# A change to a kernel

A Trainium2 kernel in raw Bass. Each change is traced through the code before it is run; then its result is given, and at the end why.

## The inputs

From the reference program:

~~~python
D_MODEL = 1024
BATCH = 1
SEQ = 1024
DEPTH = 2
DEC_BATCH = 1
DEC_SEQ = 64
PAST_LEN = 1024
CHUNK = 64
D_MIX = D_MODEL
A_WIDTH = D_MIX // 2
A_BLOCKS = 8
A_BLOCK_W = A_WIDTH // A_BLOCKS
CONV_W = 4
LRU_C = 8.0
B_HEAD_DIM = 64
B_WIDTH = D_MIX // 4
B_HEADS = B_WIDTH // B_HEAD_DIM
IDX_HEADS = 8
IDX_DIM = 32
TOPK_MAX = 256
C_HALF = 32
C_HEAD_DIM = 2 * C_HALF
C_WIDTH = D_MIX // 4
C_HEADS = C_WIDTH // C_HEAD_DIM
Q_BLOCK = 128
EPS = 1e-6
IN_SIZES = (A_WIDTH, A_WIDTH, B_WIDTH, B_WIDTH, B_WIDTH, B_WIDTH, IDX_HEADS * IDX_DIM, IDX_DIM, IDX_HEADS,
            C_WIDTH, C_WIDTH, C_WIDTH, C_WIDTH)
D_IN = sum(IN_SIZES)
kernel_name = 'hybrid_rglru_dsa_diffattn_stream_step'
~~~

The reference program's inputs, by name, type and shape:

~~~text
x_prompt: float32 [1, 1024, 1024]
x_sample: float32 [1, 64, 1024]
cache_a_conv: float32 [2, 1, 3, 512]
state_a_h: float32 [2, 1, 512]
cache_b_k: float32 [2, 1, 1024, 4, 64]
cache_b_v: float32 [2, 1, 1024, 4, 64]
cache_b_kidx: float32 [2, 1, 1024, 32]
cache_c_k: float32 [2, 1, 1024, 4, 64]
cache_c_v: float32 [2, 1, 1024, 4, 64]
norm_pre: float32 [2, 1024]
norm_post: float32 [2, 1024]
w_in: float32 [2, 1024, 3368]
w_out: float32 [2, 1024, 1024]
a_conv_w: float32 [2, 4, 512]
a_conv_b: float32 [2, 512]
a_rg_w: float32 [2, 8, 64, 64]
a_rg_b: float32 [2, 512]
a_in_w: float32 [2, 8, 64, 64]
a_in_b: float32 [2, 512]
a_lambda: float32 [2, 512]
c_lam_q1: float32 [2, 32]
c_lam_k1: float32 [2, 32]
c_lam_q2: float32 [2, 32]
c_lam_k2: float32 [2, 32]
c_subln: float32 [2, 64]
~~~

## The kernel

This version passes the check below. Parts that the changes do not touch are left out, as marked.

~~~python
import concourse.bass as bass
from concourse import mybir
from contextlib import ExitStack
DEPTH = 2
P = 128
DM = 1024
KT = DM // P
NPR, NSA = 1024, 64
N = NPR + NSA
NT = 9
SAMPLE = NT - 1
PAST = 1024
AW = 512
AJ = AW // P
TAPS = 4
AXW = (TAPS - 1) + NPR + (TAPS - 1) + NSA
ACW = AXW - (TAPS - 1)
AS0 = NPR + TAPS - 1
HB, DB = 4, 64
HC, DC = 4, 64
CHALF = 32
HI, DI = 8, 32
TOPK = 256
EPS = 1e-6
LRU_C = 8.0
BW = 256
UW = 256
BANK = 512
LOWEST = -3.4028234663852886e38
MASKED = -1e30
UNITS = ["iq", "ik", "ax0", "ax1", "cq", "bq", "ag0", "ag1", "ck", "bk", "bv", "bg", "cg", "cv"]
RING = 2
C_CONVW, C_CONVB, C_RB, C_IB, C_LAM, C_BUF, C_H0 = 0, 16, 20, 24, 28, 32, 44
C_GPRE, C_INIT, C_LAMV, C_SUB = 48, 56, 58, 58 + 4 * CHALF
C_N = C_SUB + DC
def rows(t):
    return P if t < SAMPLE else NSA
def width(t):
    return P * (t + 1) if t < SAMPLE else PAST + NSA
def pieces(w):
    return [(c, min(BANK, w - c)) for c in range(0, w, BANK)]
def even_pieces(w):
    n = -(-w // BANK)
    return [(w // n * i, BANK * i, w // n) for i in range(n)]
TOKENS = [(0, 384), (384, 384), (768, 320)]
FBANKS = 4
GATE = [(0, 364), (364, 364), (728, 363)]
TMG = [(0, 2), (2, 4), (4, 6), (6, 8), (8, 9)]
GATES_AT = [3, 5, 7, 9]
ROOT_AT = 14
SCORED = [t for t in range(NT) if width(t) > TOPK]
SC0, _at = {}, 0
for _t in SCORED:
    SC0[_t] = _at
    _at += width(_t)
SCW = _at
IXW = SCW // 2 + N
ORDER = [7, SAMPLE, 6, 0, 1, 2, 3, 4, 5]
BITS = 31
SPLITS = [6, 2, BITS - 8]
SHARED = 10
ACT_TILES = [6, 7, SAMPLE]
DVE_TILES = [t for t in SCORED if t not in ACT_TILES]
ND = len(DVE_TILES)
NS = len(SCORED)
COUNTS_AT = [3, 4, 4, 5, 6, 6, 7, 8, 8, 9]
FIRST_PROJ = 3
QUOTA = {0: 3, 1: 3, 2: 3, 3: 3, 4: 2, 5: 2, 6: 1}
YTR = 2
LAST_ROWS = [("tm", "cv", 3), ("tm", "cv", 4)]
def units_of(t, kind):
    return 2 if (t, kind) == (SAMPLE, "B") else 4
ATT = [(t, kind, h) for t in ORDER for kind in "CB" for h in range(units_of(t, kind))]
NTH = [ORDER.index(t) for t, _, _ in ATT]
FIRST = [NTH.index(n) for n in range(NT)] + [len(ATT)]
FIRST_B = [FIRST[n] + 4 for n in range(NT)]
def maps_of(i):
    t, kind, _ = ATT[i]
    return 2 if kind == "C" and t != SAMPLE else 1
def last_map(n, kind):
    i = (FIRST_B[n] if kind == "C" else FIRST[n + 1]) - 1
    return ("qk", i, maps_of(i) - 1)
def proj_steps(t):
    return KT if t == SAMPLE else 2 * KT
def schedule():
    units = ATT
    steps = []
    waiting = []
    finish = []
    hold = [FIRST[ORDER.index(SAMPLE) + 1] + FIRST_PROJ]
    def qk(i):
        return [("qk", i, m) for m in range(maps_of(i))]
    def take(i, most):
        new = []
        while waiting and most and i >= hold[0]:
            n, q = waiting.pop(0)
            new.append(("proj", n, q))
            most -= 1
            if q == proj_steps(ORDER[n]) - 1:
                new.append(("square", n))
                finish.append(n)
                hold[0] = i + 2
        return new
    steps += qk(0) + LAST_ROWS
    for i, (t, kind, h) in enumerate(units):
        nk = -(-width(t) // P)
        groups = [("tr", i, g) for g in range(-(-nk // 4))]
        nxt = qk(i + 1) if i + 1 < len(units) else []
        rows_now = [("rows", finish.pop(0))] if finish else []
        quota = QUOTA.get(t, 0)
        pv = [("pv", i - 1)] if i else []
        steps += nxt[:1]
        if len(groups) == 1:
            steps += take(i, 1) + pv + rows_now + nxt[1:] + take(i, quota - 1) + groups
        else:
            steps += rows_now + nxt[1:] + take(i, 1) + groups[:1] + take(i, quota - 1) + pv + groups[1:]
        n = NTH[i]
        if i - FIRST[n] == YTR and n:
            steps.append(("ytr", n - 1))
            waiting += [(n - 1, q) for q in range(proj_steps(ORDER[n - 1]))]
    last = len(units)
    hold[0] = last
    steps.append(("pv", last - 1))
    steps += [("rows", n) for n in finish]
    while waiting:
        hold[0] = last
        new = take(last, 2 * KT)
        steps += new + ([("rows", new[-1][1])] if new[-1][0] == "square" else [])
    steps.append(("ytr", NT - 1))
    waiting += [(NT - 1, q) for q in range(proj_steps(ORDER[-1]))]
    hold[0] = last
    new = take(last, 2 * KT)
    steps += new + [("rows", NT - 1)]
    return steps
def front():
    def mm(u, s, p):
        return [("mm", u, s, p, k) for k in range(KT)]
    steps = [("xt", 0), ("xt", 1), ("xt", 2)] + mm("iq", 0, 0) + [("xt", 3)] + mm("iq", 1, 0)
# ... lines 139 to 142 left out
    def after_piece(done):
        new = []
        if done in GATES_AT:
            j = GATES_AT.index(done)
            new += [("ga", j, g, p) for g in range(2) for p in range(3)]
        if done == ROOT_AT:
            new.append(("root",))
        return new
# ... lines 151 to 180 left out
KPIECES = [(u, s, p) for u in ("ck", "bk") for s in range(2) for p in range(len(TOKENS))]
STAGE = 384
STEPS = schedule()
FRONT = front()
STACKED = [n for n in range(NT) if ORDER[n] != SAMPLE]
PAD_C_AT = [FIRST_B[n] if ORDER[n] != SAMPLE else FIRST[n] + 1 for n in range(NT - 1)] + [None]
MAPS = [s for s in STEPS if s[0] == "qk"]
SLOT = {k: n for n, k in enumerate(MAPS)}
RINGJOB = {k: n for n, k in enumerate([("fm",) + s[1:4] if s[0] == "mm" else s for s in FRONT + LAST_ROWS
                                       if s[0] in ("ga", "tm") or (s[0] == "mm" and s[4] == 0)])}
XJOB = {k: n for n, k in enumerate([s for s in FRONT if s[0] in ("xt", "iw", "iqs", "ix", "ixr")])}
UNIT_END = {u: ("fm", u, 1, 2) for u in UNITS[:10]} | {u: ("tm", u, len(TMG) - 1) for u in UNITS[10:]}
UNIT_END["ik"] = ("fm", "ik", 0, 1)
IKW = N // 4
TJOB = {k: n for n, k in enumerate([s for s in STEPS if s[0] in ("tr", "ytr")])}
def groups_of(i):
    return -(-(-(-width(ATT[i][0]) // P)) // 4)
def build(nc, x0, w_in, acst, gate_w, npost, w_out, ckT, kidxT, vcache,
          y, o_k, o_ik, o_v, o_conv, o_h):
    f32, bf16, i32, u16 = mybir.dt.float32, mybir.dt.bfloat16, mybir.dt.int32, mybir.dt.uint16
    ALU = mybir.AluOpType
    ACT = mybir.ActivationFunctionType
    X = mybir.AxisListType.X
    ctx = ExitStack()
    with ctx:
        f32r = mybir.dt.float32r
        room = [nc.sbuf_base]
        def region(name, cols):
            at = (room[0] + 31) // 32 * 32
            room[0] = at + 4 * cols
            return nc.alloc_sbuf_tensor_at(name, [P, cols], f32, offset=at), at
        def rounded(name, cols, at):
            return nc.alloc_sbuf_tensor_at(name, [P, cols], f32r, offset=at)
        def sb(name, cols, dt=f32):
            at = (room[0] + 31) // 32 * 32
            room[0] = at + cols * (2 if dt == bf16 else 4)
            return nc.alloc_sbuf_tensor_at(name, [P, cols], dt, offset=at)
# ... lines 218 to 243 left out
        qk = r_qk[:, :].rearrange("p (c n) -> p c n", c=8)
# ... lines 245 to 285 left out
        ex = [r_sc[:, b * N:(b + 1) * N] for b in range(4)]
# ... lines 287 to 315 left out
        lamjunk = r_q1[:, 0:CHALF]
        sub2 = sb("sub2", DC)
        ps = ctx.enter_context(nc.psum_tensor("ps", [P, 8 * BANK], f32))
        slot_ap = [ps[:, 0:3 * BANK], ps[:, 3 * BANK:6 * BANK]]
        tbank = ps[:, 6 * BANK:7 * BANK]
        obank = ps[:, 7 * BANK:7 * BANK + 2 * DC]
        mixb = ps[:, 2 * BANK:4 * BANK].rearrange("p (s b) -> p s b", s=2)
        SEMS = []
        def sem(name):
            s = ctx.enter_context(nc.semaphore(name))
            SEMS.append(s)
            return s
        ring_filled = [sem("ring_filled%d" % b) for b in range(FBANKS)]
# ... lines 329 to 334 left out
        o_filled, o_drained = sem("o_filled"), sem("o_drained")
        mix_filled, mix_drained = sem("mix_filled"), sem("mix_drained")
        x_in = [sem("x_in%d" % t) for t in range(NT)]
        cst_in, wg_zero, wg_in = sem("cst_in"), sem("wg_zero"), sem("wg_in")
# ... lines 339 to 362 left out
        negm_ready, comb_ready = sem("negm_ready"), sem("comb_ready")
# ... lines 364 to 369 left out
        setup = ctx.enter_context(nc.semaphore("setup"))
        bits_made = ctx.enter_context(nc.semaphore("bits_made"))
        diag_made = ctx.enter_context(nc.semaphore("diag_made"))
# ... lines 373 to 409 left out
                pool.wait_ge(diag_made, 2)
                for h in range(2):
                    nc.gpsimd.tensor_copy(diag2[0:NSA, NSA * h:NSA * (h + 1)], diagm[0:NSA, 0:NSA])
        def on_slot(key, w=3 * BANK, r=P):
            slot = slot_ap[SLOT[key] % 2][0:r, :]
            if ATT[key[1]][0] != SAMPLE and SLOT[key] % 2:
                slot = slot[:, BANK:]
            return slot[:, 0:min(w, slot.shape[1])]
        def wait_filled(eng, key):
            n = SLOT[key]
            eng.wait_ge(filled[n % 2], n // 2 + 1)
        def wait_drained(eng, key):
            n = SLOT[key]
            eng.wait_ge(drained[n % 2], n // 2 + 1)
        def drains(ins, key):
            return ins.then_inc(drained[SLOT[key] % 2], 1)
        def on_ring(key, w=BANK, r=P):
            b = RINGJOB[key] % FBANKS
            return ps[0:r, BANK * b:BANK * b + w]
        def wait_ring_filled(eng, key):
            n = RINGJOB[key]
            eng.wait_ge(ring_filled[n % FBANKS], n // FBANKS + 1)
        def wait_ring_drained(eng, key):
            n = RINGJOB[key]
            eng.wait_ge(ring_drained[n % FBANKS], n // FBANKS + 1)
        def drains_ring(ins, key):
            return ins.then_inc(ring_drained[RINGJOB[key] % FBANKS], 1)
        def wait_unit(eng, u, s):
            for p in range(len(TOKENS)):
                wait_ring_drained(eng, ("fm", u, s, p))
        def on_x(key, w=2 * BANK, r=P):
            b = FBANKS + 2 * (XJOB[key] % 2)
            return ps[0:r, BANK * b:BANK * b + w]
        def wait_x_filled(eng, key):
            n = XJOB[key]
            eng.wait_ge(x_filled[n % 2], n // 2 + 1)
        def wait_x_drained(eng, key):
            n = XJOB[key]
            eng.wait_ge(x_drained[n % 2], n // 2 + 1)
        def drains_x(ins, key):
            return ins.then_inc(x_drained[XJOB[key] % 2], 1)
        def tokens_ready(eng):
            for key in list(RINGJOB)[-FBANKS:]:
                wait_ring_drained(eng, key)
        def sample_v(kt, kind, h):
            n = 2 * DB if kind == "B" else DB
            col = (0 if kind == "B" else BW) + n * h
            if kt < PAST // P:
                return vc[:, kt, col:col + n], P
            col = {"B": 0, "C": 2}[kind] * BW + n * h
            return vg[0:NSA, SAMPLE, col:col + n], NSA
        def evac_pT(eng, copy, i, g):
            r, w = P, width(ATT[i][0])
            eng.wait_ge(t_filled, TJOB[("tr", i, g)] + 1)
            if i >= 2 and g == 0:
                eng.wait_ge(o_filled, i - 1)
            k0, k1 = 4 * g, min(4 * g + 4, w // P)
            src = tbank.rearrange("p (c n) -> p c n", c=4)
            ins = None
            if k1 > k0:
                ins = copy(pT[i % 2][:, k0:k1, 0:r], src[:, 0:k1 - k0, 0:r])
            if w % P and k1 < 4 * g + 4 and k1 == w // P:
                ins = copy(pT[i % 2][0:w % P, k1, 0:r], src[0:w % P, k1 - k0, 0:r])
            ins.then_inc(t_drained, 1)
        def combine(dve, link, i, f):
            t, kind, h = ATT[i]
            r, w = P, width(t)
            vec = nc.vector
            for m in range(maps_of(i)):
                wait_drained(dve, ("qk", i, m))
            d = [den[0:r, (f + m) % 4:(f + m) % 4 + 1] for m in range(2)]
            rr = [rden[0:r, 2 * (i % 2) + m:2 * (i % 2) + m + 1] for m in range(2)]
            if kind == "B":
                vec.reciprocal(rr[0], d[0]).then_inc(comb_ready, 1)
                return
            if t == SAMPLE:
                link(vec.reciprocal(rr[0], d[0]))
                r1 = rr[0][NSA:P, :]
                vec.tensor_tensor(r1, r1, nlam[NSA:P, :], ALU.mult).then_inc(comb_ready, 1)
                return
            vec.reciprocal(rr[0], d[0])
            link(vec.reciprocal(rr[1], d[1]))
            cf = mixc[0:r, i % 2:i % 2 + 1]
            link(vec.tensor_scalar(cf, d[0], rr[1], nlam[0:r, :], ALU.mult, ALU.mult))
            e0, e1 = ex[2 * (i % 2)][0:r, 0:w], ex[2 * (i % 2) + 1][0:r, 0:w]
            vec.scalar_tensor_tensor(e0, e1, cf, e0, ALU.mult, ALU.add).then_inc(comb_ready, 1)
        def divide(dve, i, link):
            t, kind, h = ATT[i]
            n, r = NTH[i], rows(t)
            vec = nc.vector
            dve.wait_ge(o_filled, i + 1)
            if n >= 2 and kind == "C" and h == 0:
                dve.wait_ge(t_filled, TJOB[("ytr", n - 2)] + 1)
            if kind == "C" and h == 0 and n >= 1:
                dve.wait_ge(y_ready, 2 * n - 1)
            col = (BW if kind == "C" else 0) + DC * h * (4 // units_of(t, kind))
            yy = yt[n % 2][0:r, col:col + DC]
            rr = rden[:, 2 * (i % 2):2 * (i % 2) + 1]
            if t < SAMPLE:
                vec.tensor_scalar(yy, obank[:, 0:DC], rr, None, ALU.mult).then_inc(o_drained, 1)
            elif kind == "C":
                link(vec.tensor_scalar(ysq[NSA:P, :], obank[NSA:P, 0:DC], rr[NSA:P, :], None, ALU.mult))
                link(vec.tensor_copy(ysq[0:NSA, :], ysq[NSA:P, :]))
                vec.scalar_tensor_tensor(yy, obank[0:NSA, 0:DC], rr[0:NSA, :], ysq[0:NSA, :], ALU.mult,
                                         ALU.add).then_inc(o_drained, 1)
            else:
                link(vec.tensor_scalar(ysq[NSA:P, :], obank[NSA:P, DC:2 * DC], rr[NSA:P, :], None, ALU.mult))
                link(vec.tensor_copy(yt[n % 2][0:NSA, col + DC:col + 2 * DC], ysq[NSA:P, :]))
                vec.tensor_scalar(yy, obank[0:NSA, 0:DC], rr[0:NSA, :], None, ALU.mult).then_inc(o_drained, 1)
            dve.wait_ge(o_drained, i + 1)
            if kind == "C":
                vec.scalar_tensor_tensor(ysq[0:r, :], yy, 1.0 / DC, yy, ALU.mult, ALU.mult,
                                         accum_out=msc[0:r, h:h + 1]).then_inc(yh_ready, 1)
        for layer in range(DEPTH):
            x_from = y if layer else x0
            with nc.Block() as block:
                @block.sync
                def _(sp):
                    def load_x(t):
                        r0 = P * t
                        sp.dma_start(xt[t][0:rows(t), :], x_from[r0:r0 + rows(t), :]).then_inc(x_in[t], 16)
                    def load_unit(u):
                        if u >= RING:
                            wait_ring_filled(sp, UNIT_END[UNITS[u - RING]])
                        sp.dma_start(ring[u % RING], w_in[layer, u]).then_inc(w_ready[u % RING], 16)
# ... lines 535 to 566 left out
                    def cross_c(n):
                        r = rows(ORDER[n])
                        for half, ready in zip(qc, (qc_hi, qc_lo)):
                            sp.wait_ge(ready, 4 * STACKED.index(n) + 4)
                            for g in range(2):
                                for m in range(2):
                                    p0, p1 = DB * g + CHALF * m, DB * (1 - g) + CHALF * m
                                    sp.dma_start(half[p1:p1 + CHALF, g, m, :, 0:r].bitcast(f32),
                                                 half[p0:p0 + CHALF, g, m, :, 0:r].bitcast(f32))\
                                      .then_inc(qc_in, 16)
                    def cross_b(n):
                        r = rows(ORDER[n])
                        for half, ready in zip(qb, (qb_hi, qb_lo)):
                            sp.wait_ge(ready, 2 * STACKED.index(n) + 2)
                            for g in range(2):
                                sp.dma_start(half[DB * (1 - g):DB * (2 - g), g, :, 0:r].bitcast(f32),
                                             half[DB * g:DB * (g + 1), g, :, 0:r].bitcast(f32)).then_inc(qb_in, 16)
# ... lines 584 to 603 left out
                    last = max(i for i, (t, _, _) in enumerate(ATT) if t == SAMPLE)
                    def finish(n):
                        t = ORDER[n]
                        r, r0 = rows(t), P * t
                        if n >= 1:
                            sp.wait_ge(res_ready, n)
                        sp.dma_start(xres[0:r, :], x_from[r0:r0 + r, :]).then_inc(xres_in, 16)
                    def store(n):
                        t = ORDER[n]
                        r, r0 = rows(t), P * t
                        sp.wait_ge(res_ready, n + 1)
                        sp.dma_start(y[r0:r0 + r, :], res[0:r, :]).then_inc(y_stored, 16)
# ... lines 616 to 618 left out
                    for s in STEPS:
# ... lines 620 to 625 left out
                        elif s == ("pv", last):
                            sp.wait_ge(o_filled, last + 1)
                            sp.dma_start(wo, w_out[layer]).then_inc(wo_in, 16)
                        elif s[0] == "rows":
# ... lines 630 to 636 left out
                def _(pool):
                    steps = [0]
                    def link(ins):
                        steps[0] += 1
                        ins.then_inc(pool_step, 1)
                        pool.wait_ge(pool_step, steps[0])
# ... lines 643 to 705 left out
                    def pad_c(n):
# ... lines 707 to 723 left out
                        for g in range(4):
                            rg = slice(CHALF * g, CHALF * (g + 1))
                            nc.gpsimd.tensor_copy(qc[0][rg, g // 2, g % 2, :, 0:r],
                                                  qk[rg, QK0["cq"]:QK0["cq"] + 2, cols]).then_inc(qc_hi, 1)
                            pool.wait_ge(qc_hi, 4 * len(before) + g + 1)
                        for g in range(4):
# ... lines 730 to 735 left out
                    def pad_b(n):
# ... lines 737 to 752 left out
                        for g in range(2):
                            rg = slice(DB * g, DB * (g + 1))
                            nc.gpsimd.tensor_copy(qb[0][rg, g, :, 0:r],
                                                  qk[rg, QK0["bq"]:QK0["bq"] + 2, cols]).then_inc(qb_hi, 1)
                            pool.wait_ge(qb_hi, 2 * len(before) + g + 1)
                        for g in range(2):
# ... lines 759 to 765 left out
                    for s in STEPS:
# ... lines 767 to 804 left out
                        elif s[0] == "rows":
                            n = s[1]
                            r = rows(ORDER[n])
                            pool.wait_ge(mix_drained, n + 1)
                            pool.wait_ge(xres_in, 16 * (n + 1))
                            nc.gpsimd.tensor_tensor(res[0:r, :], res[0:r, :], xres[0:r, :], ALU.add)\
                              .then_inc(res_ready, 1)
                @block.scalar
                def _(act):
# ... lines 814 to 821 left out
                    act.wait_ge(lam_s, 2)
                    nc.scalar.activation(lams[:, 2:4], lams[:, 0:2], ACT.Exp).then_inc(lam_e, 1)
                    act.wait_ge(sp_e, 1)
                    nc.scalar.activation(spt[:, 1, :], spt[:, 0, :], ACT.Exp, scale=-1.0).then_inc(sp_e, 1)
                    def evac_fm(u, s, p):
                        key = ("fm", u, s, p)
# ... lines 828 to 878 left out
                    def weights_out():
                        key = ("iw",)
                        wait_x_filled(act, key)
                        nc.scalar.activation(sm[:, 32:32 + SAMPLE * HI], on_x(key, SAMPLE * HI), ACT.Copy)
                        drains_x(nc.scalar.activation(sm[0:NSA, 32 + SAMPLE * HI:32 + NT * HI],
                                                      on_x(key, NT * HI)[0:NSA, SAMPLE * HI:NT * HI], ACT.Copy), key)
                    def stack_out(t, half):
                        key = ("iqs", t, half)
                        r = rows(t)
                        wait_x_filled(act, key)
                        if t in SCORED[2:] and half == 0:
                            wait_x_filled(act, ("ix", SCORED[SCORED.index(t) - 2], HI - 1))
                        src = on_x(key).rearrange("p (g n) -> p g n", g=2)[:, :, 0:2 * r]\
                            .rearrange("p g (c n) -> p g c n", c=2)
                        drains_x(nc.scalar.activation(iqs4[SCORED.index(t) % 2][:, 2 * half:2 * half + 2, :, 0:r], src,
                                                      ACT.Copy), key)
# ... lines 895 to 910 left out
                    def gate_out(j, g, p):
# ... lines 912 to 927 left out
                        act.wait_ge(cvl_done, j + 1)
                        nc.scalar.activation(ax[j][:, 0:ACW], tw[b], ACT.Exp, scale=nsp8[:, j:j + 1]).then_inc(ez_ready, 1)
                        act.wait_ge(ez_ready, j + 1)
                        nc.scalar.activation(tw[b], tw[b], ACT.Tanh, scale=sp4[:, j:j + 1]).then_inc(tanh_ready, 1)
                    def rows_out(u, g):
                        key = ("tm", u, g)
                        t0, t1 = TMG[g]
                        wait_ring_filled(act, key)
                        if u == UNITS[10] and g == 0:
                            act.wait_ge(ya_ready, AJ)
                            act.wait_ge(hl_ready, 1)
                        c = VG0[u] * BW
                        fn = ACT.Silu if u[1] == "g" else ACT.Copy
                        if t0 == SAMPLE:
                            for j in range(2):
                                cj = c + BW // 2 * j
                                ins = nc.scalar.activation(vg[0:NSA, SAMPLE, cj:cj + BW // 2],
                                                           on_ring(key, BW // 2)[NSA * j:NSA * (j + 1), :], fn)
                            drains_ring(ins, key)
                            return
                        src = on_ring(key, (t1 - t0) * BW).rearrange("p (t n) -> p t n", n=BW)
                        drains_ring(nc.scalar.activation(vg[:, t0:t1, c:c + BW], src, fn), key)
                    def count_out(b):
                        act.wait_ge(cand_ready, b + 1)
                        for t in ACT_TILES:
                            c, r = SCORED.index(t), rows(t)
                            nc.scalar.activation(unsel[t][0:r, :], sc[t][0:r, :], ACT.Sign, scale=-1.0,
                                                 bias=cb.bitcast(f32)[0:r, c:c + 1],
                                                 accum_out=cnt[0:r, c:c + 1]).then_inc(act_counted, 1)
# ... lines 957 to 973 left out
                            rows_out(s[1], s[2])
                        elif s[0] == "count":
                            count_out(s[1])
                    act.wait_ge(sel_ready, len(SCORED))
                    nmap = 0
                    for s in STEPS:
                        if s[0] == "qk":
                            i, m = s[1], s[2]
                            r, w = P, width(ATT[i][0])
                            c = nmap % 4
                            act.wait_ge(negm_ready, nmap + 1)
                            if i >= 2:
                                last = TJOB[("tr", i - 2, groups_of(i - 2) - 1)]
                                act.wait_ge(t_filled, last + 1)
                            ins = nc.scalar.activation(ex[2 * (i % 2) + m][0:r, 0:w], on_slot(s, w, r), ACT.Exp,
                                                       bias=negm[0:r, c:c + 1], accum_out=den[0:r, c:c + 1])
                            drains(ins, s)
                            nmap += 1
                        elif s[0] == "tm":
                            rows_out(s[1], s[2])
                        elif s[0] == "tr" and ATT[s[1]][1] == "C":
                            i, g = s[1], s[2]
                            evac_pT(act, nc.scalar.copy, i, g)
                        elif s[0] == "ytr":
                            n = s[1]
                            t = ORDER[n]
                            r = rows(t)
                            act.wait_ge(t_filled, TJOB[s] + 1)
                            src = tbank.rearrange("p (c n) -> p c n", c=4)[:, :, 0:r]
                            dst = yT4[:, t, :, 1, :, 0:r]
                            nc.scalar.activation(dst, src.rearrange("p (a c) n -> p a c n", a=2), ACT.Copy)\
                              .then_inc(t_drained, 1)
                        elif s[0] == "square":
                            n = s[1]
                            r = rows(ORDER[n])
                            act.wait_ge(mix_filled, n + 1)
                            if n >= 1:
                                act.wait_ge(sso_ready, n)
                            if n >= 2:
                                act.wait_ge(rso_ready, n - 1)
                            if ORDER[n] == SAMPLE:
                                act.wait_ge(y_stored, 16 * n)
                                nc.scalar.activation(res2[0:r, 1, :], mixb[NSA:P, 1, :], ACT.Copy).then_inc(half_out, 1)
                                nc.scalar.activation(mixsq2[0:r, 0, :], mixb[0:r, 0, :], ACT.Square,
                                                     accum_out=sso[0:r, n % 2:n % 2 + 1])
                                act.wait_ge(half_out, 1)
                                nc.scalar.activation(mixsq2[0:r, 1, :], res2[0:r, 1, :], ACT.Square,
                                                     accum_out=sso2[0:r, :]).then_inc(sso_ready, 1)
                                continue
                            nc.scalar.activation(mixsq2[0:r, :, :], mixb[0:r, :, :], ACT.Square,
                                                 accum_out=sso[0:r, n % 2:n % 2 + 1]).then_inc(sso_ready, 1)
                @block.vector
                def _(dve):
                    steps = [0]
                    def link(ins):
                        steps[0] += 1
                        ins.then_inc(dve_step, 1)
                        dve.wait_ge(dve_step, steps[0])
# ... lines 1032 to 1041 left out
                    def scale_x(t):
                        r = rows(t)
                        dve.wait_ge(rs_ready, t + 1)
                        vec.tensor_scalar(xt[t][0:r, :], xt[t][0:r, :], rsx[0:r, t:t + 1], None,
                                          ALU.mult).then_inc(xs_ready, 1)
# ... lines 1047 to 1143 left out
                    def count(bound, tiles, op=ALU.is_ge):
                        for t in tiles:
                            c = SCORED.index(t)
                            b = bound if isinstance(bound, float) else bound[0:rows(t), c:c + 1]
                            ins = vec.tensor_scalar(unsel[t][0:rows(t), :], sc[t][0:rows(t), :], b, None,
                                                    op, ALU.add, accum_out=cnt[0:rows(t), c:c + 1])
                        return ins
# ... lines 1151 to 1162 left out
                    link(vec.scalar_tensor_tensor(cb, v, bits[:, 0:1], smask, ALU.bitwise_or, ALU.bitwise_xor))
                    def search(first, rounds):
                        for b in range(first, first + rounds):
                            link(count(cb.bitcast(f32), SCORED))
                            link(vec.tensor_scalar(kb, cnt, float(TOPK), float(2 ** (BITS - 1 - b)),
                                                   ALU.is_lt, ALU.mult))
                            if b + 1 < BITS:
                                link(vec.scalar_tensor_tensor(cb, kb, bits[:, b + 1:b + 2], cb,
                                                              ALU.bitwise_or, ALU.bitwise_xor))
                            else:
                                link(vec.tensor_tensor(cb, cb, kb, ALU.bitwise_xor))
                    def search_shared(first, rounds):
                        for n in range(rounds):
                            b = first + n
# ... lines 1177 to 1255 left out
                    dve.wait_ge(lam_ready, 1)
                    first = {i: MAPS.index(("qk", i, 0)) for i in range(len(ATT))}
                    nmap = 0
                    for s in STEPS:
                        if s[0] == "qk":
                            i, m = s[1], s[2]
                            r, w = P, width(ATT[i][0])
                            c = nmap % 4
                            if m == 0 and i >= 1:
                                combine(dve, link, i - 1, first[i - 1])
                            wait_filled(dve, s)
                            if nmap >= 4:
                                wait_drained(dve, MAPS[nmap - 4])
                            vec.tensor_reduce(negm[0:r, c:c + 1], on_slot(s, w, r), X, ALU.max, negate=True)\
                               .then_inc(negm_ready, 1)
                            nmap += 1
                        elif s[0] == "tr":
                            i, g = s[1], s[2]
                            if g == 0 and i == len(ATT) - 1:
                                combine(dve, link, i, first[i])
                            if ATT[i][1] == "B":
                                evac_pT(dve, vec.tensor_copy, i, g)
                            if g == 0 and i >= 1:
                                divide(dve, i - 1, link)
                        elif s[0] == "pv" and s[1] == len(ATT) - 1:
                            divide(dve, s[1], link)
                        elif s[0] == "rows":
                            n = s[1]
                            r = rows(ORDER[n])
                            dve.wait_ge(rso_ready, n + 1)
                            if n == 0:
                                dve.wait_ge(gpost_in, 16)
                            else:
                                dve.wait_ge(y_stored, 16 * n)
                            if ORDER[n] == SAMPLE:
                                for j, src in enumerate((mixb[0:r, 0, :], res2[0:r, 1, :])):
                                    ins = vec.scalar_tensor_tensor(res2[0:r, j, :], src, rso[0:r, n % 2:n % 2 + 1],
                                                                   gpost2[0:r, j, :], ALU.mult, ALU.mult)
                                ins.then_inc(mix_drained, 1)
                                continue
                            vec.scalar_tensor_tensor(res2[0:r, :, :], mixb[0:r, :, :],
                                                            rso[0:r, n % 2:n % 2 + 1], gpost2[0:r, :, :],
                                                     ALU.mult, ALU.mult).then_inc(mix_drained, 1)
                @block.tensor
                def _(pe):
                    def wait_free(key):
                        n = SLOT[key]
                        if n >= 2:
                            pe.wait_ge(drained[n % 2], n // 2)
                    def fills(ins, key):
                        ins.then_inc(filled[SLOT[key] % 2], 1)
                    def wait_ring_free(key):
                        n = RINGJOB[key]
                        if n >= FBANKS:
                            pe.wait_ge(ring_drained[n % FBANKS], n // FBANKS)
                    def fills_ring(ins, key):
                        ins.then_inc(ring_filled[RINGJOB[key] % FBANKS], 1)
                    def wait_x_free(key):
                        n = XJOB[key]
                        if n >= 2:
                            pe.wait_ge(x_drained[n % 2], n // 2)
                    def fills_x(ins, key):
                        ins.then_inc(x_filled[XJOB[key] % 2], 1)
                    def transpose_x(t):
                        r = rows(t)
                        key = ("xt", t)
                        wait_x_free(key)
                        pe.wait_ge(xs_ready, t + 1)
                        for k in range(KT):
                            ins = nc.tensor.transpose(on_x(key)[:, P * k:P * k + r], xt[t][0:r, P * k:P * (k + 1)],
                                                      ident[0:r, 0:r])
                        fills_x(ins, key)
                    def unit_in(u):
                        n = UNITS.index(u)
                        pe.wait_ge(w_ready[n % RING], 16 * (n // RING + 1))
                        return ring[n % RING]
# ... lines 1332 to 1358 left out
                    def head_weights():
                        key = ("iw",)
                        for p in range(2):
                            wait_ring_drained(pe, ("fm", "ik", 0, p))
                        wait_x_free(key)
                        for t in range(NT):
                            ins = nc.tensor.transpose(on_x(key)[0:rows(t), HI * t:HI * (t + 1)],
                                                      iwT[:, P * t:P * t + rows(t)], ident[0:HI, 0:HI])
                        fills_x(ins, key)
                    def stack(t, half):
                        key = ("iqs", t, half)
                        r = rows(t)
                        wait_x_free(key)
                        for g in (2 * half, 2 * half + 1):
                            rg = slice(DI * g, DI * (g + 1))
                            b0 = BANK * (g % 2)
                            for n, m in enumerate((selh, sell)):
                                ins = nc.tensor.matmul(on_x(key)[:, b0:b0 + 2 * r], m[rg, :],
                                                       iq3[n][rg, :, P * t:P * t + r], start=(n == 0), stop=(n == 1))
                        fills_x(ins, key)
                    def index(t, h):
                        key = ("ix", t, h)
                        if h == 0:
                            wait_x_drained(pe, ("iqs", t, 0))
                            wait_x_drained(pe, ("iqs", t, 1))
                        wait_x_free(key)
                        q = iqs4[SCORED.index(t) % 2][:, h % 4, h // 4, :]
                        keys = iks if t < SAMPLE else ikcs
                        for c0, b0, cn in even_pieces(min(width(t), PAST)):
                            ins = nc.tensor.matmul(on_x(key)[:, b0:b0 + cn], q, keys[:, c0:c0 + cn], start=True, stop=True)
                        fills_x(ins, key)
                    def index_rest():
                        key = ("ixr",)
                        wait_x_free(key)
                        for h in range(HI):
                            q = iqs4[SCORED.index(SAMPLE) % 2][:, h % 4, h // 4, :]
                            ins = nc.tensor.matmul(on_x(key)[:, NSA * h:NSA * (h + 1)], q, iks[:, NPR:N],
                                                   start=True, stop=True)
                        fills_x(ins, key)
                    def gates(j, g, p):
                        key = ("ga", j, g, p)
                        c0, cn = GATE[p]
                        if (j, g, p) == (0, 0, 0):
                            pe.wait_ge(wg_in, 32)
                        if (g, p) == (0, 0):
                            pe.wait_ge(conv_done, j + 1)
                        wait_ring_free(key)
                        fills_ring(nc.tensor.matmul(on_ring(key, cn), wg[:, j, g, :], ac[j][:, c0:c0 + cn],
                                                    start=True, stop=True), key)
# ... lines 1408 to 1455 left out
                    for s in STEPS:
                        if s[0] == "qk":
                            i, m = s[1], s[2]
                            t, kind, h = ATT[i]
                            r, w = P, width(t)
                            if t == SAMPLE and not seen_sample:
                                pe.wait_ge(kc_in, 32)
                                seen_sample = True
                            wait_free(s)
                            n = NTH[i]
                            if h == 0 and m == 0:
                                if t == SAMPLE:
                                    pe.wait_ge(qs_ready, 1 if kind == "C" else 2)
                                elif kind == "C":
                                    pe.wait_ge(qc_in, 16 * 8 * (STACKED.index(n) + 1))
                                else:
                                    pe.wait_ge(qb_in, 16 * 4 * (STACKED.index(n) + 1))
                            g, c = h % 2, h // 2 if units_of(t, kind) == 4 else h
                            cc = (2 if kind == "C" else 0) + c
                            masked = unsel.get(t) if kind == "B" else None
                            if masked is not None:
                                pe.wait_ge(sel_ready, SCORED.index(t) + 1)
                            for c0, cn in pieces(w):
                                out = on_slot(s)[0:r, c0:c0 + cn]
                                diag = t < SAMPLE and c0 + cn == w and masked is None
                                more = diag or masked is not None
                                if t == SAMPLE:
                                    q = (qsc[:, g, c, :, :] if kind == "C" else qsb[:, c, :, :])\
# ... lines 1484 to 1513 left out
                        elif s[0] == "pv":
# ... lines 1515 to 1531 left out
                            ins.then_inc(o_filled, 1)
                        elif s[0] == "ytr":
                            n = s[1]
                            t = ORDER[n]
                            r = rows(t)
                            pe.wait_ge(t_drained, TJOB[s])
# ... lines 1538 to 1540 left out
                                                          yt[n % 2][0:r, P * c:P * (c + 1)], ident[0:r, 0:r])
                            ins.then_inc(t_filled, 1)
                        elif s[0] == "proj":
                            n, part = s[1], s[2]
                            t = ORDER[n]
                            r = rows(t)
                            if part == 0:
                                if n:
                                    pe.wait_ge(mix_drained, n)
                                else:
                                    last = FIRST[ORDER.index(SAMPLE) + 1] - 1
                                    wait_drained(pe, ("qk", last, 0))
                                    wait_drained(pe, ("qk", last - 1, 0))
                                pe.wait_ge(t_drained, TJOB[("ytr", n)] + 1)
                            if n == 0 and part == 0:
                                pe.wait_ge(wo_in, 16)
                                pe.wait_ge(ya_ready, AJ)
                            k = part % KT
                            yk = ag[:, k, P * t:P * t + r] if k < AJ else yTb[k - AJ][t][:, 0:r]
                            if t == SAMPLE:
                                for j in range(2):
                                    ins = nc.tensor.matmul(mixb[NSA * j:NSA * (j + 1), j, :], yk,
                                                           wo[:, k, BANK * j:BANK * (j + 1)],
                                                           start=(k == 0), stop=(k == KT - 1))
                            else:
                                half = part // KT
                                ins = nc.tensor.matmul(mixb[:, half, :], yk, wo[:, k, BANK * half:BANK * (half + 1)],
                                                       start=(k == 0), stop=(k == KT - 1))
                            if part == proj_steps(t) - 1:
# ... lines 1570 to 1573 left out
def kernel(x_prompt, x_sample, cache_a_conv, state_a_h, cache_b_k, cache_b_v, cache_b_kidx, cache_c_k, cache_c_v,
# ... lines 1575 to 1580 left out
    L = DEPTH
# ... lines 1582 to 1589 left out
    def cols(name):
        a, n = col[name]
        return w[..., a:a + n]
    units = []
# ... lines 1594 to 1600 left out
    def channels(a, n):
        return np.asarray(a).reshape(L, n, AJ, P).transpose(0, 3, 1, 2)
# ... lines 1603 to 1614 left out
    def heads_first(a):
        return np.asarray(a).reshape(L, PAST, 2, P).transpose(0, 3, 2, 1)
# ... lines 1617 to 1632 left out
    args = [nc.dram_tensor(n, a.shape, mybir.dt.float32, kind="ExternalInput").ap() for n, a in arrays.items()]
    args += [nc.dram_tensor(n, s, mybir.dt.float32, kind="ExternalOutput").ap() for n, s in outs.items()]
# ... lines 1635 to 1643 left out
    def group(g):
        s = slice(0, NPR) if g == 0 else slice(NPR, N)
        return [c(o_conv[g]), c(o_h[g]), c(o_k[0][:, None, s]), c(o_v[0][:, None, s]), c(o_ik[:, None, s]),
                c(o_k[1][:, None, s]), c(o_v[1][:, None, s])]
    return tuple([c(y[None, 0:NPR]), c(y[None, NPR:N])] + group(0) + group(1))
~~~

## The check

Each version is built for the chip and then run in the instruction-level simulator with its race detector on. The run must end, and the outputs must be finite and agree with the reference within bounds. A version can fail by a data race, a semaphore race, a deadlock, NaN or inf, wrong values, a read of memory that it has not written, or a refusal by the build. The simulator fills memory that was never written with NaN and refuses most reads of bytes that still belong to an earlier tile.

## Change 1, to the kernel above

~~~diff
--- before.py
+++ after.py
@@ -67,6 +67,8 @@
 FIRST_PROJ = 3
 QUOTA = {0: 3, 1: 3, 2: 3, 3: 3, 4: 2, 5: 2, 6: 1}
 YTR = 2
+NARROW_MIX = (1, 3)
+NARROW_END = 7
 LAST_ROWS = [("tm", "cv", 3), ("tm", "cv", 4)]
 def units_of(t, kind):
     return 2 if (t, kind) == (SAMPLE, "B") else 4
@@ -82,51 +84,80 @@
     return ("qk", i, maps_of(i) - 1)
 def proj_steps(t):
     return KT if t == SAMPLE else 2 * KT
+def mix_place(n):
+    return 1 if n in NARROW_MIX else 2 if n == NT - 2 else 0
+def same_place(n):
+    return [m for m in range(n) if mix_place(m) == mix_place(n)]
 def schedule():
     units = ATT
     steps = []
     waiting = []
     finish = []
     hold = [FIRST[ORDER.index(SAMPLE) + 1] + FIRST_PROJ]
-    def qk(i):
-        return [("qk", i, m) for m in range(maps_of(i))]
+    begun = [0]
+    def scores(i):
+        new = []
+        if begun[0] <= i < len(units):
+            begun[0] = i + 1
+            if i:
+                new.append(("comb", i - 1))
+            for m in range(maps_of(i)):
+                new += [("qk", i, m), ("exp", i, m)]
+        return new
     def take(i, most):
         new = []
         while waiting and most and i >= hold[0]:
-            n, q = waiting.pop(0)
+            n, q = waiting[0]
+            if n >= NT - 2 and i < len(units):
+                break
+            waiting.pop(0)
             new.append(("proj", n, q))
             most -= 1
             if q == proj_steps(ORDER[n]) - 1:
                 new.append(("square", n))
-                finish.append(n)
-                hold[0] = i + 2
+                late = 1 if width(units[min(i, len(units) - 1)][0]) > BANK else 2
+                finish.append((i + late, n))
+                if mix_place(n + 1) == mix_place(n):
+                    hold[0] = i + late + 1
         return new
-    steps += qk(0) + LAST_ROWS
+    steps += scores(0) + LAST_ROWS
     for i, (t, kind, h) in enumerate(units):
         nk = -(-width(t) // P)
         groups = [("tr", i, g) for g in range(-(-nk // 4))]
-        nxt = qk(i + 1) if i + 1 < len(units) else []
-        rows_now = [("rows", finish.pop(0))] if finish else []
+        rows_now = [("rows", finish.pop(0)[1])] if finish and finish[0][0] <= i else []
         quota = QUOTA.get(t, 0)
-        pv = [("pv", i - 1)] if i else []
-        steps += nxt[:1]
+        pv = [("pv", i - 1), ("div", i - 1)] if i else []
+        n = NTH[i]
+        ytr = []
+        if i - FIRST[n] == YTR and n:
+            ytr = [("ytr", n - 1)]
+        nxt = scores(i + 1)
+        if not nxt:
+            nxt = [("comb", i)]
         if len(groups) == 1:
-            steps += take(i, 1) + pv + rows_now + nxt[1:] + take(i, quota - 1) + groups
+            steps += nxt[:3] + take(i, 1) + pv + rows_now + nxt[3:] + ytr + take(i, quota - 1) + groups
+        elif t == SAMPLE or (True and kind == "B"):
+            steps += nxt
+            steps += rows_now + ytr + take(i, 1) + groups[:1]
+            ahead = []
+            if i + 2 < len(units) and maps_of(i + 1) == maps_of(i + 2) == 1:
+                ahead = [("qk", i + 2, 0), ("exp", i + 2, 0)]
+                begun[0] = i + 3
+            steps += ahead[:1] + take(i, quota - 1) + (groups[1:2] + pv if ahead else pv + groups[1:2])
+            steps += groups[2:] + ahead[1:]
         else:
-            steps += rows_now + nxt[1:] + take(i, 1) + groups[:1] + take(i, quota - 1) + pv + groups[1:]
-        n = NTH[i]
-        if i - FIRST[n] == YTR and n:
-            steps.append(("ytr", n - 1))
+            steps += rows_now + nxt + ytr + take(i, 1) + groups[:1] + take(i, quota - 1) + pv + groups[1:]
+        if ytr:
             waiting += [(n - 1, q) for q in range(proj_steps(ORDER[n - 1]))]
     last = len(units)
     hold[0] = last
-    steps.append(("pv", last - 1))
-    steps += [("rows", n) for n in finish]
+    steps += [("pv", last - 1), ("div", last - 1)]
+    steps += [("rows", n) for _, n in finish]
     while waiting:
         hold[0] = last
         new = take(last, 2 * KT)
-        steps += new + ([("rows", new[-1][1])] if new[-1][0] == "square" else [])
-    steps.append(("ytr", NT - 1))
+        steps += new + ([("rows", new[-1][1])] if new[-1][0] == "square" and new[-1][1] < NT - 2 else [])
+    steps += [("ytr", NT - 1), ("rows", NT - 2)]
     waiting += [(NT - 1, q) for q in range(proj_steps(ORDER[-1]))]
     hold[0] = last
     new = take(last, 2 * KT)
@@ -319,7 +350,8 @@
         slot_ap = [ps[:, 0:3 * BANK], ps[:, 3 * BANK:6 * BANK]]
         tbank = ps[:, 6 * BANK:7 * BANK]
         obank = ps[:, 7 * BANK:7 * BANK + 2 * DC]
-        mixb = ps[:, 2 * BANK:4 * BANK].rearrange("p (s b) -> p s b", s=2)
+        banks = ps[:, :].rearrange("p (s b) -> p s b", b=BANK)
+        mixbs = [banks[:, 2:4, :], banks[:, 4:6, :], banks[:, 0:2, :]]
         SEMS = []
         def sem(name):
             s = ctx.enter_context(nc.semaphore(name))
@@ -413,7 +445,7 @@
         def on_slot(key, w=3 * BANK, r=P):
             slot = slot_ap[SLOT[key] % 2][0:r, :]
             if ATT[key[1]][0] != SAMPLE and SLOT[key] % 2:
-                slot = slot[:, BANK:]
+                slot = slot[:, BANK:] if width(ATT[key[1]][0]) > BANK else ps[0:r, BANK:2 * BANK]
             return slot[:, 0:min(w, slot.shape[1])]
         def wait_filled(eng, key):
             n = SLOT[key]
@@ -977,7 +1009,7 @@
                     act.wait_ge(sel_ready, len(SCORED))
                     nmap = 0
                     for s in STEPS:
-                        if s[0] == "qk":
+                        if s[0] == "exp":
                             i, m = s[1], s[2]
                             r, w = P, width(ATT[i][0])
                             c = nmap % 4
@@ -985,9 +1017,9 @@
                             if i >= 2:
                                 last = TJOB[("tr", i - 2, groups_of(i - 2) - 1)]
                                 act.wait_ge(t_filled, last + 1)
-                            ins = nc.scalar.activation(ex[2 * (i % 2) + m][0:r, 0:w], on_slot(s, w, r), ACT.Exp,
+                            ins = nc.scalar.activation(ex[2 * (i % 2) + m][0:r, 0:w], on_slot(("qk", i, m), w, r), ACT.Exp,
                                                        bias=negm[0:r, c:c + 1], accum_out=den[0:r, c:c + 1])
-                            drains(ins, s)
+                            drains(ins, ("qk", i, m))
                             nmap += 1
                         elif s[0] == "tm":
                             rows_out(s[1], s[2])
@@ -1007,6 +1039,7 @@
                             n = s[1]
                             r = rows(ORDER[n])
                             act.wait_ge(mix_filled, n + 1)
+                            mixb = mixbs[mix_place(n)]
                             if n >= 1:
                                 act.wait_ge(sso_ready, n)
                             if n >= 2:
@@ -1261,8 +1294,6 @@
                             i, m = s[1], s[2]
                             r, w = P, width(ATT[i][0])
                             c = nmap % 4
-                            if m == 0 and i >= 1:
-                                combine(dve, link, i - 1, first[i - 1])
                             wait_filled(dve, s)
                             if nmap >= 4:
                                 wait_drained(dve, MAPS[nmap - 4])
@@ -1270,18 +1301,16 @@
                                .then_inc(negm_ready, 1)
                             nmap += 1
                         elif s[0] == "tr":
-                            i, g = s[1], s[2]
-                            if g == 0 and i == len(ATT) - 1:
-                                combine(dve, link, i, first[i])
-                            if ATT[i][1] == "B":
-                                evac_pT(dve, vec.tensor_copy, i, g)
-                            if g == 0 and i >= 1:
-                                divide(dve, i - 1, link)
-                        elif s[0] == "pv" and s[1] == len(ATT) - 1:
+                            if ATT[s[1]][1] == "B":
+                                evac_pT(dve, vec.tensor_copy, s[1], s[2])
+                        elif s[0] == "comb":
+                            combine(dve, link, s[1], first[s[1]])
+                        elif s[0] == "div":
                             divide(dve, s[1], link)
                         elif s[0] == "rows":
                             n = s[1]
                             r = rows(ORDER[n])
+                            mixb = mixbs[mix_place(n)]
                             dve.wait_ge(rso_ready, n + 1)
                             if n == 0:
                                 dve.wait_ge(gpost_in, 16)
@@ -1463,6 +1492,8 @@
                                 seen_sample = True
                             wait_free(s)
                             n = NTH[i]
+                            if h == 0 and m == 0 and n == NARROW_END:
+                                pe.wait_ge(mix_drained, NARROW_MIX[-1] + 1)
                             if h == 0 and m == 0:
                                 if t == SAMPLE:
                                     pe.wait_ge(qs_ready, 1 if kind == "C" else 2)
@@ -1544,13 +1575,17 @@
                             n, part = s[1], s[2]
                             t = ORDER[n]
                             r = rows(t)
+                            mixb = mixbs[mix_place(n)]
                             if part == 0:
-                                if n:
-                                    pe.wait_ge(mix_drained, n)
-                                else:
-                                    last = FIRST[ORDER.index(SAMPLE) + 1] - 1
-                                    wait_drained(pe, ("qk", last, 0))
-                                    wait_drained(pe, ("qk", last - 1, 0))
+                                if same_place(n):
+                                    pe.wait_ge(mix_drained, same_place(n)[-1] + 1)
+                                if mix_place(n) == 2:
+                                    wait_drained(pe, MAPS[-1])
+                                    wait_drained(pe, MAPS[-2])
+                                if not same_place(n):
+                                    wide = FIRST[ORDER.index(SAMPLE) + (1 if n == 0 else 2)] - 1
+                                    wait_drained(pe, ("qk", wide, 0))
+                                    wait_drained(pe, ("qk", wide - 1, 0))
                                 pe.wait_ge(t_drained, TJOB[("ytr", n)] + 1)
                             if n == 0 and part == 0:
                                 pe.wait_ge(wo_in, 16)
~~~

### Trace

1. The hunks, in diff order.
   - Constants `NARROW_MIX`, `NARROW_END`.
   - `mix_place`, `same_place`, and a rewritten `schedule()` with new steps "comb", "exp", "div" and an `ahead` score map.
   - `mixbs`: three PSUM places, banks 2-3, 4-5 and 0-1.
   - `on_slot`: slot 1 of a non-sample map of width at most 512 moves from bank 4 to bank 1.
   - ACT: exp on its own step; square reads `mixbs`.
   - DVE: combine and divide on their own steps; rows reads `mixbs`.
   - PE: a `mix_drained` wait at n = 7; new waits before proj part 0.

2. Numbering. ORDER gives widths 1024, 1088, 896, 128, 256, 384, 512, 640, 768. FIRST = 0, 8, 14, 22, 30, 38, 46, 54, 62, 70. Maps per tile are 12, except 6 for the sample. Map indices start at 0, 12, 18, 30, 42, 54, 66, 78, 90.

3. Are all combs emitted exactly once? At i = 4, `scores(5)` gives comb 4, qk 5, exp 5, and `ahead` adds qk 6 with `begun` = 7. At i = 5, `scores(6)` is empty, so `nxt = [("comb", 5)]`. At i = 69, `scores(70)` is empty and comb 69 follows. Each unit gets one comb, and the map order stays the unit order.

4. Does the ahead map deadlock or overwrite? qk 6 waits for map 4's drain (`n - 2`), whose exp 4 is already issued earlier. exp 6 sits after the last group of tr 4 and waits for its `t_filled`, so `ex[0]` is free. `negm` and `den` rotate over four and DVE waits `MAPS[nmap - 4]`. `rden` parity: comb i follows div i-2. At i = 6 the sample's qk 8 goes ahead and waits on `qs_ready` and `kc_in`; their producers are in left-out lines. The printed lines show no cycle.

5. Projection timing. proj 0 takes one part per unit at i = 17..21, then three per unit, and squares at i = 25; rows 0 is at 27. proj 1 starts in the same take at 25, squares at 28, rows at 30. proj 2 runs 28..33, rows 35. proj 3 runs 33..38, rows 40. proj 4 runs 41..46, rows 48; hold 49. proj 5 runs 49..54, rows 55; hold 56. proj 6 runs 57..64, rows 65. proj 7 runs at the end, then ytr 8, rows 7, proj 8, square 8, rows 8.

6. Can proj overwrite an undrained place? The wait is `same_place(n)[-1] + 1`: n = 2 needs 1, n = 3 needs 2, n = 4 needs 3, n = 5 needs 5, n = 6 needs 6, n = 8 needs 7. Each named rows step comes earlier in STEPS. n = 7 has no predecessor and waits for both last maps. `rso[n % 2]` also holds: proj n follows rows n-2 in each case, n = 7 through proj 6's wait for 6. The square of the sample waits `y_stored` 16, produced by rows 0 at i = 27, before 28. These places are ordered.

7. Places against score banks. Place 1 (banks 4-5) first opens at i = 25 and waits for maps of units 21 and 20, the last wide ones before n = 7. The return to wide at n = 7 waits `mix_drained` 4, meaning rows 3, at i = 40. Place 0 avoids non-sample maps, and unit 13 and 12 drains cover the sample. All closed.

8. The moved slot: are slots 0 and 1 still disjoint? Before, slot 0 had banks 0-2 and slot 1, outside the sample, banks 4-5. Now a narrow slot-1 map lives in bank 1, which a wide slot-0 map also covers. `wait_free` only waits `drained[n % 2]` for `n // 2`, the same slot's previous map. The two width changes therefore need checking.

9. Wide to narrow. Unit 21's map is index 29, slot 1, banks 4-5. qk(22,0) is index 30, slot 0, bank 0, and waits for map 28, the last wide one in banks 0-1. qk(22,1) is index 31 in bank 1, issued after that same wait. This entry closes by parity.

10. Narrow to wide. Unit 53 (t = 3, width 512, B) is index 77, odd: `ps[0:r, BANK:2 * BANK]`, bank 1, columns 512..1023. qk(54,0) is index 78, slot 0. t = 4 has width 640, so `pieces` gives (0, 512) and (512, 128); the second piece writes columns 512..639, in bank 1. Its `wait_free` is `drained[0] >= 39`, covering index 76 only. Map 77's readers are the DVE `tensor_reduce` and the ACT exp, whose drain is `drained[1] >= 39`.

11. Does another wait order them? Around i = 52 and 53 the steps are: comb 52, qk(53,0), exp(53,0), pv 51, div 51, tr 52, comb 53, qk(54,0).
   - PE pv 51 needs tr 51's evacuation, which precedes the reduce of 77 on DVE.
   - tr 52 needs exp 52 and comb 52; DVE does comb 52 before the reduce of 77. Its `t_drained` count covers tr 51. Part of the tr block is left out, but its data needs reach no further.
   - proj 5's parts in the middle carry no wait.
   - At qk(54,0): `mix_drained >= 4` was met near i = 40; `qc_in` comes from cross_c behind pad_c for n = 7, scheduled at `PAD_C_AT[6]` = 50, before unit 53's map. pad_c's body is left out, but it sits before map 77 in the step order.
   Nothing printed makes PE wait for exp(53,0) or for its reduce. qk(54,1), index 79, would wait for 77, one map too late.

12. Consequence. PE may write bank 1 while DVE or ACT reads map 77 there. The PSUM page of the Trainium skill says that a TensorE write beside a ScalarE or VectorE access to one bank and quadrant is a collision, and that the bank must be guarded by semaphore. Here even the bytes overlap.

13. End of the kernel. proj 7 in banks 0-1 waits for MAPS[-1] and MAPS[-2], so it is clean. In the next layer the Block boundary separates the work.

14. Weighing. The scheduler, the mix places, `rso` and the ahead maps hold on the printed lines. The one fault is the narrow-to-wide crossing at map 78, unordered with the readers of map 77. It is unordered on every schedule, so a race detector should report it in layer 0. Residual doubt rests on the left-out waits in tr and pad_c. The forecast is a data race in PSUM bank 1.

Verdict before the run: it fails with a data race (chance of passing: 13 in 100).

### Result

The version failed with a data race.

~~~text
PsumBankConflict: PSUM bank conflict (core 0): PE WRITE(ps) and the earlier DVE READ(ps) both use PSUM bank 1, partitions 0-31, and nothing orders them: the earlier instruction is DVE instruction #895 and engine PE is only synchronized with DVE instructions through #894.
Prior Instruction I-3883 : DVE TensorReduce wait:S[drained_b]>=37 out=[dt.float32@sm_68_set+153:[[256, 128], [1, 1]]] in=[dt.float32@ps_set+512:[[4096, 128], [1, 512]]] op=AluOpType.max axis=AxisListType.X negate=True  update:S[negm_ready]++1
Current Instruction I-6813 :  PE Matmult out=[dt.float32@ps_set+512:[[4096, 128], [1, 128]]] in=[dt.float32r@kst_c_76_set+512:[[4352, 128], [1, 128]], dt.float32r@qc_hi_78_set:[[1024, 128], [1, 128]]] start_tensor_calc=True stop_tensor_calc=False tile_size=(128, 128) tile_position=(0, 0) 
~~~

## Trying a fix

Steps 10 and 11 found it: DVE's `drained_b` >= 37 and `ps+512` are map 77's reduce; PE's 128 columns at `ps+512` are map 78's second piece. PE must wait for unit 53's drain, beside the `NARROW_END` wait, the only such crossing.

~~~diff
--- before.py
+++ after.py
@@ -1495,4 +1495,5 @@
                             if h == 0 and m == 0 and n == NARROW_END:
                                 pe.wait_ge(mix_drained, NARROW_MIX[-1] + 1)
+                                wait_drained(pe, ("qk", FIRST[NARROW_END] - 1, 0))
                             if h == 0 and m == 0:
                                 if t == SAMPLE:
~~~

The wait is `drained[1]` >= 39, raised by exp(53,0), which itself waits for DVE's reduce of map 77, so both readers precede the write. That exp needs only earlier PE work, tr 51 included, so no cycle appears. At unit 58 the same wait is already met. Bank 4-5 stays guarded by `mix_drained` 4. The main risk is a second fault after map 78, in the late proj steps or the left-out lines. Chance of passing: 85 in 100.

The patched version passed the check.

The run confirms the forecast: the added wait ends the conflict and no second fault shows; the patched version was not run on a chip. It cures the fault, because map 77's drain follows both its readers. It orders slightly more than the fault needs: map 78's first piece, in bank 0, is held as well, though only its second needs the wait. A wait in the `pieces(w)` loop before that second piece should be enough; that was not run, and the matmul lines of the loop are left out.

## Why change 1 failed

The Trainium skill's PSUM page decides it: two engines in one bank and quadrant at once collide, so the bank needs a semaphore, and `wait_free` counts drains of its own slot only. Before the change, odd-slot maps outside the sample kept `slot[:, BANK:]`, banks 4-5, apart from slot 0. If the accesses overlapped on a chip, the collision would raise an error and the colliding reads would mostly return wrong data (not run).

The trace in hindsight. The trace's forecast was right. Step 10 decided it, with step 11 ruling out other waits; both recount correctly. Step 4 is false in its label: "qk 6 waits for map 4's drain". Unit 6 is map 10, and it waits for map 8, the map of unit 4; map 4 belongs to unit 2. The conclusion there survives. Step 11 rested partly on left-out tr lines and `pad_c`; the message settles that doubt for the reduce. Step 4's `qs_ready` and `kc_in` producers were left out as well, but the patched version ran to its end. Step 14's "in layer 0" is not named in the message, but its DVE instruction #895 falls in layer 0.

To carry over. When a change moves one slot of a two-slot PSUM buffer by tile width, list the banks of both slots on each side of every width switch. Where a write after the switch enters a bank that the other slot used before it, check that the write is ordered after that slot's last reader there; a write into a bank that only its own slot used needs no such wait.
